# A change to a kernel

A Trainium2 kernel in raw Bass. Each change is traced through the code before it is run; then its result is given, and at the end why.

## The inputs

From the reference program:

~~~python
D_MODEL = 2048
BATCH = 1
SEQ = 256
DEPTH = 1
HEAD_DIM = 128
N_MIX_HEADS = D_MODEL // HEAD_DIM
A_HEADS = N_MIX_HEADS // 4
B_HEADS = (N_MIX_HEADS - A_HEADS) // 2
C_HEADS = N_MIX_HEADS - A_HEADS - B_HEADS
A_DK = HEAD_DIM
A_DV = HEAD_DIM
A_W = A_HEADS * A_DK
B_W = B_HEADS * HEAD_DIM
C_W = C_HEADS * HEAD_DIM
MIX_W = A_W + B_W + C_W
IN_SPLITS = [A_W, A_W, A_W, A_W, B_W, B_W, B_W, B_HEADS, C_W, C_W, C_W]
IN_COLS = sum(IN_SPLITS)
A_CHUNK = 64
B_Q_BLOCK = 128
C_BLOCK = 256
C_TOPK = 3
C_Q_BLOCK = 64
D_FF = 5632
CONV_W = 3
PLE_DIM = 256
EPS = 1e-6
TINY = 1e-30
NEG = -1e30
MIX_WIDTH = D_MODEL
BLOCK = 128
SWA_HEADS = 16
SWA_KV_HEADS = 2
SWA_HEAD_DIM = 64
SWA_GROUP = SWA_HEADS // SWA_KV_HEADS
WINDOW = 128
REL_BUCKETS = 32
REL_MAX_DIST = 128
MLA_HEADS = 8
MLA_Q_RANK = 384
MLA_KV_RANK = 128
MLA_NOPE_DIM = 128
MLA_ROPE_DIM = 64
MLA_V_DIM = 128
MLA_QK_DIM = MLA_NOPE_DIM + MLA_ROPE_DIM
ROPE_THETA = 10000.0
D_FF_2 = 4 * D_MODEL
OFF_SWA_Q = 0
def setup_inputs(seed=0):
    out = dict(first_inputs(seed))
    for name, value in second_inputs(seed + 1).items():
        if name != "x":
            out[name + "_2"] = value
    return out
def setup_inputs(seed=0):
    import zlib
    import numpy as np
    out = dict(_drawn_inputs(seed))
    spreads = {}
    factors = {'attn_norm': 3.946,
     'fox_bf': 4.395,
     'hgrn_onorm': 8.0,
     'fox_qnorm': 8.0,
     'fox_knorm': 8.0,
     'moba_qnorm': 8.0,
     'moba_knorm': 8.0,
     'ffn_norm': 4.233,
     'conv_b': 8.0,
     'ple_norm': 64.0,
     'b_mod_2': 5.096,
     'attn_norm_g_2': 8.0,
     'swa_sinks_2': 200.0,
     'rel_bias_2': 12.301,
     'mla_q_norm_g_2': 31.587,
     'mla_kv_norm_g_2': 38.469,
     'mlp_norm_g_2': 22.836,
     'final_norm_g_2': 21.845}
    for name, (base, spread) in spreads.items():
        noise = np.random.default_rng([zlib.crc32(name.encode()), seed]).standard_normal(out[name].shape)
        drawn = base * np.exp(spread * noise) if base else spread * noise
        out[name] = __import__('jax').numpy.asarray(drawn.astype(out[name].dtype))
    for name, factor in factors.items():
        out[name] = (out[name] * factor).astype(out[name].dtype)
    return out
~~~

## The kernel

This version passes the check below. Parts that the changes do not touch are left out, as marked.

~~~python
from contextlib import ExitStack
import numpy as np
import concourse.bass as bass
from concourse import mybir
F32 = mybir.dt.float32
F32R = mybir.dt.float32r
ACT = mybir.ActivationFunctionType
ALU = mybir.AluOpType
AX = mybir.AxisListType
P = 128
T = 256
DM = 2048
KB = DM // P
# ... lines 14 to 27 left out
CH = 8
# ... lines 29 to 43 left out
NMOD = 2 * 6 * KB
# ... lines 45 to 47 left out
for _name, _k in (("attn", 16), ("ffn", 16), ("ple", 16), ("attn2", 16), ("mlp2", 16),
                  ("fq", 1), ("fk", 1), ("mq", 1), ("mk", 1), ("onorm", 1), ("lb", 4),
                  ("qn", 3), ("kvn", 1), ("bf", 1), ("sink", 16), ("eps", 1), ("bmod", 96), ("conv", 4 * (D_FF // P))):
# ... lines 51 to 62 left out
        before = dict(self.n)
# ... lines 64 to 85 left out
def build(nc, a):
    ctx = ExitStack()
    with ctx:
# ... lines 89 to 121 left out
        modp = at("modp", [P, NMOD], 186.25)
# ... lines 123 to 173 left out
        hs2 = [at("hs2a", [P, CH, 2, T], 128, F32R), at("hs2b", [P, CH, 2, T], 64, F32R)]
# ... lines 175 to 188 left out
        tap_col = lambda n, j, i: par[:, COLS["conv"][0] + 4 * (CH * n + j) + i:COLS["conv"][0] + 4 * (CH * n + j) + i + 1]
# ... lines 190 to 196 left out
        s_modu, s_mod = sem("mod_used"), sem("mod_ready")
# ... lines 198 to 232 left out
        s_xT, s_xtok, s_xa, s_last = map(sem, ("x_transposed", "x_by_token", "x_summed", "first_tokens_done"))
# ... lines 234 to 261 left out
            if kind == "full":
                return [(0, [(t, 8 * h + t) for t in range(8)], h == 0, h == 1)]
            if kind == "eight":
                return [(h, [(t, t) for t in range(8)], True, True)]
            if kind == "quad":
                return [(2 * h + b, [(4 * b + k, k) for k in range(4)], True, True) for b in range(2)]
            raise ValueError(kind)
        NBLK = {"full": 1, "eight": 2, "quad": 4}
        XPAIR = [xs[:, k, :, :] for k in range(KB)]
        XFFN = XPAIR[0:8] + [xc[:, k, :, :] for k in range(8)]
        XP = [px[:, k, :, :] for k in range(2)]
        XD = [xd[:, k, :, :] for k in range(KB)]
        XOF = {"attn": XPAIR, "ffn": XFFN, "ple": XPAIR, "attn2": XD, "mlp2": XD}
        SPLIT_COLS = {U_A + U_B - 1: (32, 64), FIRST["in2"][0] + U_IN2 - 1: (64, P)}
        XLAT = [xlat[:, k, :, :] for k in range(4)]
        XMIX = {"out": [xm[:, k, :, :] for k in range(KB // 2)] + XPAIR[8:16], "out2": XPAIR[8:16] + XPAIR[0:8]}
        SCALED = {"B": 3 * A_H, "C": 3 * A_H + 2 * B_H + 1}
        SCALED["out"] = SCALED["C"] + 2 * C_H
        SCALED["pleg"] = SCALED["out"] + 2 * (D_FF // P)
        SCALED["in2"] = SCALED["pleg"] + U_PLEG
        SCALED["ffn2"] = SCALED["in2"] + U_IN2
        hpairs = lambda buf, n=CH: [buf[:, j, :, :] for j in range(n)]
        EARLY_SUMS = 2
        FIRST_BLOCKS, ENTRY_SUMS = 4, {5: (0, 1), 6: (2,), 7: (3,)}
        MOD_UNIT = 5
        JOB_LAG = 3
        LEVELS = LVL + [128]
        FOX_V, FOX_J, MOBA_N = 7, 13, 2 * U_C - 9
        MIX_AT = 29
        HN_BANK = (4, 5, 7, 6)
        MOBA_J = 1
        REL_AT, VT_AT, LAT, SWA_EARLY = 24, 8, 21, 8
        MLA_J = 2
        SQ_EIGHT, SQ_QUAD, SQ_PLE = 5, 3, 10
        SUMS = lambda n: n + 3 if n else 0
        summed_to = lambda n, i=0: sqs[:, n % 2, :] if n else sqs[:, i, :]
        MERGES = lambda n: 3 * (n - 1) if n else 0
# ... lines 299 to 306 stand in the diff
        SWA_STEP = [9, 10, 12, 13, 15, 16, 18, 19, 24, 25, 27, 28, 30, 31, 33, 34, 35, 36, 37]
        swa_steps = lambda i: [s for s, at_half in enumerate(SWA_STEP) if at_half == i]
        mla_steps = lambda i: share(MLA_H + JOB_LAG, i, MLA_J, 2 * U_OUT - 1)
        out_taken = lambda steps, i: [j - JOB_LAG for j in steps(i) if j >= JOB_LAG]
        qt = lambda t: slice(t * P, (t + 1) * P)
        into = lambda j: strip[:, 2 * B_H - 1 - j:2 * B_H - 1 - j + P]
        spread = lambda j: pick[:, j:j + 1].to_broadcast([P, P])
        low_rows = lambda n: slice(32, 32 + n)
        acc_cols = lambda t, first, n: acc[t][first // 1024][:, first % 1024:first % 1024 + n]
        part = lambda t: slice(P * t, P * (2 * t + 1))
        keys = lambda t: P * (t + 1)
        TOK = {}
        for first, n, tile in ((8, A_H, vtok), (U_A + 2 * B_H, B_H, vfox), (U_A + U_B + 2 * C_H, C_H, vmoba)):
            for k in range(4):
                TOK[first + k] = (tile, 0, 512, k, 4)
            for k in range(n - 4):
                TOK[first + 4 + k] = (tile, 512, T, k, 2)
        TOK_BANKS = {512: 2, T: 1}
        assert all(n in (4, 6) for n in (A_H, B_H, C_H))
        def fox_job(h):
            return dict(scores=lambda t: [(sec[:, S0 + h, qt(t)], sec[:, S0 + B_H + h, 0:keys(t)]),
                                          (spread(h), fkey[:, 0:keys(t)])],
                        bias=causal, scale=1.0, slope=None, sink=None, row=lambda t: fqt[:, B_H * t + h:B_H * t + h + 1],
                        v=[vfox[:, q, h * P:(h + 1) * P] for q in range(2)], rows=slice(0, P), out=mix[:, A_H + h, :])
        def moba_job(h):
            return dict(scores=lambda t: [(sec[:, S1 + h, qt(t)], sec[:, S1 + C_H + h, 0:keys(t)])],
                        bias=dist, scale=None, slope=SLOPES[h], sink=None,
                        v=[vmoba[:, q, h * P:(h + 1) * P] for q in range(2)], rows=slice(0, P), out=mix[:, A_H + B_H + h, :])
        SWA_V, SWA_K, SWA_Q, CQ, CKV, KR = 0, (1, U_IN2), (2, 3, 4, 5, 10, 11, 12, 13), 6, 9, 14
        KR_HALF, KEY_ROWS = (KR, U_IN2), (slice(0, MLA_R), slice(MLA_R, P))
        QN, QR, KN, VN = 0, 8, 12, 20
        LATENT_BANKS = [2 if key else 1 for key in KEY_HALVES]
        FIRST_KEY = KEY_HALVES.index(1)
        _dst = [iter([lat[:, o + q:o + q + 2, :].rearrange("p a t -> p (a t)") for o, n in parts for q in range(0, n, 2)])
                for parts in (((QR, 4), (QN, 8)), ((VN, 8), (KN, 8)))]
        assert 168 == 148 + VN
# ... lines 343 to 402 left out
        def _(pool):
# ... lines 404 to 411 left out
            with pool.Fori(0, POOL_MODS // MOD_SLOTS - 1) as i:
                for n in range(MOD_SLOTS):
                    pool.wait_ge(s_modu, i * MOD_SLOTS + n + 1)
# ... lines 415 to 417 left out
            def mod_loads(m0, m1):
                for m in range(m0, m1):
                    pool.wait_ge(s_modu, m - MOD_SLOTS + 1)
# ... lines 421 to 436 left out
            mod_loads(POOL_MODS + 2 * MOD_SLOTS, NMOD)
# ... lines 438 to 445 left out
        def _(pe):
# ... lines 447 to 480 left out
            def unit(kind, src, xwait=None, between=None, joined=False, split=False, paired=False):
                if paired:
# ... lines 483 to 485 left out
                for half in range(2):
# ... lines 487 to 489 left out
                    pe.wait_ge(s_split if joined or split else s_round, c.val("h", hh + 1))
                    hi, lo = wh[:, hh % HS, :], wl[:, hh % HS, :]
                    for bi, tiles, first, last in gemm_blocks(kind, half):
# ... lines 493 to 495 left out
                        for n, (t, k) in enumerate(tiles):
# ... lines 497 to 501 left out
                            if split:
                                N = xh.shape[-1]
                                if joined:
# ... lines 505 to 508 left out
                            elif joined:
# ... lines 510 to 515 left out
                        if not joined and not split:
# ... lines 517 to 523 left out
            def token_unit(u, between):
                tile, at_col, width, e, of = TOK[u]
                ks = 1024 // width
                for half in range(2):
# ... lines 528 to 533 left out
                    for n in range(ks):
                        k = ks * (2 * e + half) + n
                        xh, xl = XPAIR[k][:, 0, :], XPAIR[k][:, 1, :]
# ... lines 537 to 637 left out
            def first_blocks():
                for h in range(2 * FIRST_BLOCKS):
# ... lines 640 to 646 left out
                    for g in range(2):
                        low = []
                        for k in range(4 * g, 4 * g + 4):
                            pair = XPAIR[8 * q + k]
# ... lines 651 to 667 left out
                        for k in low:
                            m = nc.tensor.matmul(PS[t][:, 0:T], lo[:, k * P:(k + 1) * P], XPAIR[k][:, 0, :], start=False, stop=False)
# ... lines 670 to 674 left out
            def projection(u, between):
                if u in TOK:
                    token_unit(u, between)
                else:
                    unit("full", XPAIR, between=between, split=u in SPLIT_COLS)
# ... lines 680 to 703 left out
            def eights(name, src, between):
                for u in range(U_OUT):
                    unit("eight", src[0:8], XS[name] if u == 0 else None, lambda q: between(2 * u + q))
                for u in range(U_OUT):
                    unit("eight", src[8:16], XS[name] + 8 if u == 0 else None, paired=0 < u < U_OUT - 2)
# ... lines 709 to 737 left out
            def x_by_token(i):
# ... lines 739 to 754 left out
            def ups(src, n=CH, name=None, late_sums=None, joined=False, paired=True, between=None):
                for j in range(n):
                    unit("full", src, XS[name] if name and j == 0 else None, joined=joined, paired=paired,
                         between=between and (lambda q: between(2 * j + q)))
                    if j == 1 and late_sums is not None:
                        square_sums(late_sums)
            ups(XFFN, name="ffn", late_sums=N_FFN, paired=False)
            ups(XFFN)
            for _ in range(NC1 - 1):
                ups(XFFN)
                down(hs)
                ups(XFFN)
            ups(XFFN, CH_LAST)
            down(hs)
            ups(XFFN, CH_LAST, paired=False, between=sums_back)
# ... lines 770 to 788 left out
            for u in range(KB // 4):
                unit("quad", hpairs(hs, CH_LAST), joined=True)
# ... lines 791 to 794 left out
            for u in range(U_PLEG):
                unit("full", XPAIR, XS["ple"] if u == 0 else None, lambda q: pleg(2 * u + q),
                     paired=u > 1 and u != REL_AT // 2)
# ... lines 798 to 824 left out
            for u in range(U_IN2):
                unit("full", XD, XS["attn2"] if u == 0 else None, lambda q: swa(2 * u + q), True, u == KR)
# ... lines 827 to 840 left out
                            m = nc.tensor.matmul(PS[4][:, k * T:(k + 1) * T], perm[:, o:o + P], ROPE[0], start=True, stop=True)
                        m.then_inc(s_pm, 1)
                    else:
                        nc.tensor.matmul(PS[4 + r % 2][:, 0:T], perm[:, 0:P], ROPE[r], start=True, stop=True).then_inc(s_pm, 1)
                if n == FIRST_KEY:
                    pe.wait_ge(s_cl, 4)
                hh, b, nb = c.n["h"], c.n["b"], LATENT_BANKS[n]
                pe.wait_ge(s_split, hh + 1)
                src = XLAT[3:4] if KEY_HALVES[n] else XLAT[0:3]
                for q in range(nb):
                    pe.wait_ge(s_evac, b + q - 3)
                    if n in VALUE_HALF:
                        out, xh, xl = PS[(b + q) % 4], src[0][:, 0, qt(q)], src[0][:, 1, qt(q)]
                        hi, lo = wh[:, hh % HS, 0:512], wl[:, hh % HS, 0:512]
                        nc.tensor.matmul(out[:, :], xh, hi, start=True, stop=False)
                        nc.tensor.matmul(out[:, :], xh, lo, start=False, stop=False)
                        m = nc.tensor.matmul(out[:, :], xl, hi, start=False, stop=True)
                        continue
                    for r in range(2):
                        out = PS[(b + q) % 4][:, r * T:(r + 1) * T]
                        for k, pair in enumerate(src):
                            t = (2 * q + r) * len(src) + k
                            hi, lo = wh[:, hh % HS, t * P:(t + 1) * P], wl[:, hh % HS, t * P:(t + 1) * P]
                            nc.tensor.matmul(out, hi, pair[:, 0, :], start=k == 0, stop=False)
                            nc.tensor.matmul(out, hi, pair[:, 1, :], start=False, stop=False)
                            m = nc.tensor.matmul(out, lo, pair[:, 0, :], start=False, stop=k == len(src) - 1)
                m.then_inc(s_used, 1)
                c.n["h"] += 1
                c.n["b"] += nb
            def mla(i):
                if i == MLA_J:
                    pe.wait_ge(s_evac, FIRST["out2"][1])
                for j in mla_steps(i):
                    if j == 0:
                        pe.wait_ge(s_kvr, len(ROPE))
                    job_step(J_MLA, mla_job, MLA_H, j)
# ... lines 877 to 884 stand in the diff
            down(hs2[0])
            down(hs2[1], last=True)
            assert c.n["h"] == 2 * UNITS and c.n["b"] == FIRST["end"][1]
        @block.scalar
        def _(act):
            c, SCALED_OF = Counts(act, h=0, b=0, t=0, g=0, y=0, k=0, a=0, u=0), []
            def rnd(h):
                if h < 2 * UNITS:
                    u = h // 2
                    if h == 0:
                        act.wait_ge(s_w0, 16)
                    elif h == 2:
                        act.wait_ge(s_w2, 16)
                    elif h in (1, 3):
                        act.wait_ge(s_raw[u], 16)
                    elif h % 2 == 0:
                        v = 16 * (u // RAW + 1)
                        act.wait_ge(s_raw[u % RAW], v + c.i * (c.per["h"] * 16 // (2 * RAW)) if c.per else v)
                    if h >= HS:
                        act.wait_ge(s_used, c.val("h", h - HS + 1))
                    nc.scalar.activation(wh[:, h % HS, :], raw[:, u % RAW, (h % 2) * 1024:(h % 2 + 1) * 1024],
                                         ACT.Copy).then_inc(s_round, 1)
            def step(after=None, between=None, first=None, late=None):
                for q in range(2):
                    if first and q == 0:
                        first()
                    rnd(c.n["h"] + LOOK)
                    c.n["h"] += 1
                    if after and q == 0:
                        after()
                    if late and q == 1:
                        late()
                    if between:
                        between(q)
            def half_copy(tmps):
                u = c.n["u"]
# ... lines 921 to 971 left out
            def hi_normed(ks):
                for k in ks:
                    act.wait_ge(s_yn, k + 1)
                    nc.scalar.activation(xs[:, k, 0, :], yn[:, k % 4, :], ACT.Identity, bias=SH2[:, k:k + 1]
                                         ).then_inc(s_yh, 1)
# ... lines 977 to 1153 left out
            def h_hi(buf, j):
                c.n["y"] += 1
                act.wait_ge(s_hy, c.val("y", c.n["y"]))
                nc.scalar.activation(buf[:, j, 0, :], yf[:, (c.n["y"] - 1) % 2, :], ACT.Copy).then_inc(s_hh, 1)
            def gates(n=CH, first=None, after=None, rooted=None):
                for j in range(n):
# ... lines 1160 to 1163 left out
                    elif rooted is not None and j == 2:
                        step(first=low_half, after=lambda: (root(rooted), tap(0, 2, 0)),
                             late=lambda: (tap(1, 1, 1), gelu(0), gelu(1)))
                    else:
                        step(first=low_half, after=lambda: tap(j - 1), late=lambda: gelu(j - 1))
            def ups(buf, n=CH, after=None, late=None, last=None):
                for j in range(n):
                    step(first=low_half if j or after else None, after=(lambda: h_hi(buf, j - 1)) if j else after,
                         late=last if last and j == n - 2 else None if j else late)
# ... lines 1173 to 1176 left out
            def downs(after, late):
                step(first=low_half, after=after, late=late)
# ... lines 1179 to 1181 left out
            ups(hs, after=lambda: tap(CH - 1), late=lambda: gelu(CH - 1))
            for _ in range(NC1 - 1):
                c.n["k"] += 1
                gates(first=low_half, after=lambda: h_hi(hs, CH - 1))
                downs(lambda: tap(CH - 1), lambda: gelu(CH - 1))
                ups(hs)
            c.n["k"] += 1
            gates(CH_LAST, low_half, lambda: h_hi(hs, CH - 1))
            downs(lambda: tap(CH_LAST - 1), lambda: gelu(CH_LAST - 1))
            ups(hs, CH_LAST, last=hi_p)
# ... lines 1192 to 1198 left out
            for n in range(2 * U_PLEP):
# ... lines 1200 to 1202 left out
                if n == 0:
                    h_hi(hs, CH_LAST - 1)
# ... lines 1205 to 1259 left out
                    act.wait_ge(s_qk, 2 + k // 3)
                    nc.scalar.activation(XLAT[k][:, 0, :], sec2[:, CQ + k, :], ACT.Copy).then_inc(s_ch, 1)
                for j in swa_steps(i):
                    job_step(J_SWA, swa_job, SWA_H, j)
                    k, r = divmod(j - JOB_LAG, 2)
                    if r and k >= 0:
                        act.wait_ge(s_oe, J_SWA + 2 * k + 2)
                        his("in2", XMIX["out2"][k:], [mix[:, k, :]])
                if i == LAT:
                    root_table()
                if i == LAT - 1:
                    act.wait_ge(s_evac, FIRST["in2"][1] + CKV + 1)
                    nc.scalar.activation(hsq4[:, :, :], sec2[:, CQ:CQ + 4, :], ACT.Square).then_inc(s_hsq, 1)
            for u in range(U_IN2):
                step((lambda: squares(N_ATTN2, 3), root_table, lambda: root(N_ATTN2))[u] if u < 3 else lambda: in2_bias(u - 1),
                     lambda q: swa(2 * u + q), late=(lambda: (in2_bias(0), in2_bias(1))) if u == 2 else None)
            for n in range(len(LATENT_BANKS)):
                rnd(c.n["h"] + LOOK)
                if n == 0:
                    in2_bias(U_IN2 - 1)
                else:
                    latent_take(n - 1)
                swa(2 * U_IN2 + n)
                c.n["h"] += 1
            latent_take(len(LATENT_BANKS) - 1)
            def mla(i):
                for j in mla_steps(i):
                    job_step(J_MLA, mla_job, MLA_H, j)
                for h in out_taken(mla_steps, i):
                    act.wait_ge(s_oe, J_MLA + h + 1)
                    his("out2", XMIX["out2"][8 + h:], [mix[:, 8 + h, :]])
            eights("out2", J_END, mla, N_MLP2, "mlp2", "mix2", lambda: shift_hi(1, SH2))
            def ups2(buf, first=None):
                for j in range(CH):
                    step((lambda: h_hi(buf, j - 1)) if j else first)
            def downs2(first, between=None):
                for u in range(KB // 2):
# ... lines 1297 to 1310 stand in the diff
                if i < 8:
                    g, t = divmod(i, 2)
                    act.wait_ge(s_xT, i + 1)
                    nc.scalar.activation(xt[:, t, 512 * g:512 * (g + 1)], PS[4 + i % 4][:, :], ACT.Copy).then_inc(s_xtok, 1)
            def token_squares(g, t):
                act.wait_ge(s_xa, 8 * (NC2 - 1) + 2 * g + t + 1)
                if g:
                    act.wait_ge(s_lsq, 2 * g + t - 1)
                nc.scalar.activation(sqt[:, t, :], xt[:, t, 512 * g:512 * (g + 1)], ACT.Square,
                                     accum_out=ssq[:, 4 * t + g:4 * t + g + 1]).then_inc(s_lsq, 1)
            def final(i):
                g, r = divmod(i - 5, 4)
                if g >= 0 and r < 2:
# ... lines 1324 to 1331 stand in the diff
            for t in range(2):
                token_squares(3, t)
                act.wait_ge(s_lsq, 7 + t)
                act.wait_ge(s_pre, 1)
                nc.scalar.activation(rcol[:, t:t + 1], ssq[:, 4 * t + 3:4 * t + 4], ACT.Sqrt, scale=1.0 / DM, bias=pre[:, t:t + 1]
                                     ).then_inc(s_rms, 1)
                act.wait_ge(s_rcol, t + 1)
                for q in range(2):
                    b = y[:, t, 512 * q:512 * (q + 1)]
                    nc.scalar.activation(b, b, ACT.Copy, scale=rcol[:, t:t + 1]).then_inc(s_fina, 1)
        @block.vector
        def _(dve):
            c = Counts(dve, h=0, b=0, c=0, m=0, g=0, y=0, l=0, t=0, k=0, a=0)
            def link(*ins):
                for i in ins:
                    i.then_inc(s_dch, 1)
                c.n["c"] += len(ins)
                dve.wait_ge(s_dch, c.val("c", c.n["c"]))
            def sub(h):
                if h < 2 * UNITS:
                    dve.wait_ge(s_round, c.val("h", h + 1))
                    if h // 2 in SPLIT_COLS:
                        o, e = SPLIT_COLS[h // 2]
                        high = wh[:, h % HS, :].rearrange("p (k c) -> p k c", c=P)[:, :, o:e]
                        full = raw[:, (h // 2) % RAW, (h % 2) * 1024:(h % 2 + 1) * 1024].rearrange("p (k c) -> p k c", c=P)
                        nc.vector.tensor_tensor(high, full[:, :, o:e], high.bitcast(F32), ALU.subtract).then_inc(s_split, 1)
                        return
                    nc.vector.tensor_tensor(wl[:, h % HS, :], raw[:, (h // 2) % RAW, (h % 2) * 1024:(h % 2 + 1) * 1024],
                                            wh[:, h % HS, :].bitcast(F32), ALU.subtract).then_inc(s_split, 1)
            def half(before=None, after=None, pre=None):
                if pre:
                    pre()
                if before:
                    dve.wait_ge(s_used, c.val("h", c.n["h"]))
                    before()
                sub(c.n["h"] + LOOK)
# ... lines 1368 to 1438 left out
            def mods(n):
                for j in range(n):
                    m = c.n["m"]
                    dve.wait_ge(s_modl[m % 2], 16 * (m // 2 + 1))
                    nc.vector.tensor_tensor_reduce(out=modraw[:, m % 2, :], in0=modraw[:, m % 2, :],
                                                   in1=cb[:, (m % 2) * 1024:(m % 2 + 1) * 1024],
                                                   scale=1.0, scalar=0.0, op0=ALU.mult, op1=ALU.add,
                                                   accum_out=modp[:, m:m + 1]).then_inc(s_modu, 1)
                    c.n["m"] += 1
            def fulls(n, ev, nmod=lambda j: 0, between=lambda i: None, late=0, jobs=lambda i: None, behind=False):
                for j in range(n):
                    if behind and j > late:
                        half(lambda: (ev(j - 1), jobs(2 * j)), after=lambda: between(2 * j))
                    else:
                        half((lambda: ev(j - 1)) if j > late else None, after=lambda: between(2 * j), pre=lambda: jobs(2 * j))
                    half((lambda: [ev(k) for k in range(late)]) if late and j == late else None,
                         after=lambda: (between(2 * j + 1), mods(nmod(j))), pre=lambda: jobs(2 * j + 1))
# ... lines 1456 to 1516 left out
            def normed_lo(ks):
                for k in ks:
                    lo(XS["mlp2n"] + k, XPAIR[k], yn[:, k % 4, :], SH2[:, k:k + 1])
# ... lines 1520 to 1716 left out
            fulls(U_A, keep_first, between=lambda i: (entry(i), hgrn(i)), late=3)
# ... lines 1718 to 1766 left out
            def gate_in(j):
                q = j % 2
                if c.n["g"] >= 2:
                    dve.wait_ge(s_conv, c.val("g", c.n["g"] - 1))
                take_scaled(hg[:, q, 2:T + 2], tk, rstd)
            def conv(j):
                q, g = j % 2, c.n["g"]
                w = lambda i: tap_col(c.n["k"], j, i)
                dve.wait_ge(s_tap, c.val("g", g + 1))
                link(nc.vector.scalar_tensor_tensor(cv[:, q, :], hg[:, q, 1:T + 1], w(1), cv[:, q, :], ALU.mult, ALU.add))
                nc.vector.scalar_tensor_tensor(cv[:, q, :], hg[:, q, 0:T], w(0), cv[:, q, :], ALU.mult, ALU.add).then_inc(s_conv, 1)
                c.n["g"] += 1
# ... lines 1779 to 1789 left out
            def h_lo(buf, j):
                l = c.n["l"]
                dve.wait_ge(s_hh, c.val("l", l + 1))
                nc.vector.tensor_tensor(buf[:, j, 1, :], yf[:, l % 2, :], buf[:, j, 0, :].bitcast(F32),
                                        ALU.subtract).then_inc(s_h, 1)
                c.n["l"] += 1
            def gates(n, first=None, lo_first=None, mod=lambda j: mods(1), rooted=None):
                def late():
                    rms_ready(rooted)
                    dve.wait_ge(s_used, c.n["h"])
                    for j in range(2):
                        gate_in(j)
                        conv(j)
                for j in range(n):
                    if rooted is not None and j in (1, 2):
                        half(after=late if j == 2 else None)
                    else:
                        half((lambda: gate_in(j - 1)) if j else first, after=(lambda: conv(j - 1)) if j else lo_first)
                    half(after=lambda: mod(j))
            def units(n, ev, first=None, lo_first=None, h_lo_of=None, mod=None, last=None, each=lambda i: None):
                for j in range(n):
                    half((lambda: ev(j - 1)) if j else first,
                         after=lambda: (h_lo_of(j - 1) if j and h_lo_of else lo_first() if lo_first and j == 0 else None,
                                        last() if last and j == n - 1 else None, each(2 * j)))
                    half(after=lambda: (mod(j) if mod else None, each(2 * j + 1)))
            def downs(first, lo_first=None, gate=None, mod=None, each=None):
                for i in range(KB):
                    half((lambda: add_blocks([i - 1], gate)) if i else first,
                         after=lo_first if i == 0 else (lambda: each(i)) if each else
                         ((lambda: mod(i // 2)) if mod and i % 2 else None))
            def lo_p():
                for k in range(2):
                    dve.wait_ge(s_yh, XS["p"] + k + 1)
                    nc.vector.tensor_tensor(XP[k][:, 1, :], pin[:, k, :], XP[k][:, 0, :].bitcast(F32), ALU.subtract
                                            ).then_inc(s_xs, 1)
            def last_down(gate=None):
                return lambda: add_blocks([KB - 1], gate)
            def sum_take(chunk, g, t):
                dst = acc_cols(t, 512 * g, 512)
                if chunk:
                    m = nc.vector.tensor_tensor(dst, bank()[:, :], dst, ALU.add)
                else:
                    m = nc.vector.tensor_copy(dst, bank()[:, :])
                m.then_inc(s_evac, 1)
            def token_downs(chunk, first, lo_first, mod):
                for i in range(2 * CH):
                    g, r = divmod(i, 4)
                    half((lambda: sum_take(chunk, g - 1, r)) if g and r < 2 else None if i else first,
                         after=lo_first if i == 0 else (lambda: mod(i // 2)) if i % 2 else None)
            def last_sums(chunk):
                return lambda: [sum_take(chunk, 3, t) for t in range(2)]
            def sums_to_x(m):
                dve.wait_ge(s_accT, m + 1)
                b = x[:, 2 * m:2 * m + 2, :].rearrange("p a t -> p (a t)")
                nc.vector.tensor_tensor(b, PS[4 + m % 4][:, :], b, ALU.add).then_inc(s_accx, 1)
            def next_taps():
                c.n["k"] += 1
            link(nc.vector.memset(hg[:, :, 0:2], 0.0))
            one_mod = lambda j: mods(1)
            gates(CH, rooted=N_FFN)
            units(CH, product, first=lambda: gate_in(CH - 1), lo_first=lambda: conv(CH - 1), h_lo_of=lambda j: h_lo(hs, j),
                  mod=one_mod)
# ... lines 1852 to 1858 stand in the diff
            units(CH_LAST, product, first=last_sums(NC1 - 1), h_lo_of=lambda j: h_lo(hs, j), mod=one_mod, last=lo_p,
                  each=sums_to_x)
            for n in range(2 * U_PLEP):
                half(None if n else (lambda: product(CH_LAST - 1)), after=(lambda: mods(1)) if n else (lambda: h_lo(hs, CH_LAST - 1)))
                c.n["b"] += 2
            dve.wait_ge(s_evac, FIRST["down1"][1])
            dve.wait_ge(s_accx, KB // 2)
            def summed(i):
                lo_x("ple", (2 * i - 2, 2 * i - 1))
                early_adds(N_PLE, i, SQ_QUAD + 1, 2)
            for i in range(KB // 2):
                half((lambda: add_joined((2 * i - 2, 2 * i - 1))) if i else None, after=(lambda: summed(i)) if i else None)
            tail(lambda: add_joined((KB - 2, KB - 1)))
            lo_x("ple", (KB - 2, KB - 1))
            square_adds(N_PLE, 2)
            def ple_in(j):
                take_scaled(yf[:, j % 2, :], tk, rstd)
            def ple_add(j):
                dve.wait_ge(s_ps, j + 1)
                link(nc.vector.tensor_tensor(up[:, j % 2, :], yf[:, j % 2, :], mix[:, j, :], ALU.mult))
                nc.vector.tensor_tensor(x[:, j, :], x[:, j, :], up[:, j % 2, :], ALU.add).then_inc(s_pled, 1)
            def mod_parts(n0, n1, done=None):
                part = modp[:, 2 * n0 * KB:2 * n1 * KB].rearrange("p (n a) -> p n a", a=2)
                m = mod[:, n0 * KB:n1 * KB]
                link(nc.vector.tensor_tensor(m, part[:, :, 0], part[:, :, 1], ALU.add))
                i = nc.vector.tensor_tensor(m, m, cols("bmod")[:, n0 * KB:n1 * KB], ALU.add)
                if done is None:
                    link(i)
                else:
                    i.then_inc(done, 1)
            def gained(n, scale, weight):
                g = gmod[:, n * KB:(n + 1) * KB]
                link(nc.vector.tensor_scalar(g, scale, 1.0, None, ALU.add))
                nc.vector.tensor_tensor(g, g, weight, ALU.mult).then_inc(s_mod, 1)
                dve.wait_ge(s_mod, n + 1)
            rest = NMOD - LATE_MODS - c.n["m"]
            assert rest >= 0 and NMOD - LATE_MODS >= 10 * KB
            def ple_first(j):
                mods(len(share(rest, j, 0, U_PLEG)))
                if j == 0:
                    square_adds(N_PLE, 3)
                if j == 1:
                    dve.wait_ge(s_modu, 4 * KB)
                    mod_parts(0, 2)
                    gained(0, SC1, cols("attn2"))
                if j == 5:
                    dve.wait_ge(s_modu, 10 * KB)
# ... lines 1906 to 1924 left out
            def swa(i):
# ... lines 1926 to 1953 left out
                if i in (2, 3):
                    mods(1)
# ... lines 1956 to 1960 left out
            fulls(U_IN2, lambda j: take_rstd("in2", j, rstd_b), between=swa, late=2, jobs=swa_jobs, behind=True)
# ... lines 1962 to 1980 left out
                            nc.vector.tensor_tensor(sec2[rows, k, :], rtmp[rows, 0, :], rtmp[rows, 1, :], ALU.add)
                        nc.vector.memset(sec2[KEY_ROWS[1], KR, :], 0.0).then_inc(s_kvr, 1)
            for n in range(len(LATENT_BANKS)):
                half(lambda: (latent_take(n - 1) if n else None, swa_jobs(2 * U_IN2 + n)),
                     after=lambda: (swa(2 * U_IN2 + n), rope(n - ROPE_AT)))
                c.n["b"] += LATENT_BANKS[n]
            tail(lambda: latent_take(len(LATENT_BANKS) - 1))
            def mla_jobs(i):
                for j in mla_steps(i):
                    if j == 0:
                        dve.wait_ge(s_kvr, len(ROPE))
                    job_step(J_MLA, mla_job, MLA_H, j)
            def mla(i):
                mods(i % 2)
                for h in out_taken(mla_steps, i - 1):
                    lo(XS["mix2"] + 8 + h, XMIX["out2"][8 + h], mix[:, 8 + h, :])
            dve.wait_ge(s_evac, FIRST["out2"][1])
            eights("out2", J_END, mla, mla_jobs, N_MLP2, "mlp2", G1, lambda: shift_lo(1, SH2))
            def relu2(j):
                y = c.n["y"]
                dve.wait_ge(s_hy, c.val("y", y - 1))
                take(up[:, j % 2, :])
                dve.wait_ge(s_evac, c.val("b", c.n["b"]))
                dve.wait_ge(s_h, c.val("y", y - 1))
                nc.vector.scalar_tensor_tensor(yf[:, y % 2, :], up[:, j % 2, :], 0.0, up[:, j % 2, :],
                                               ALU.max, ALU.mult).then_inc(s_hy, 1)
                c.n["y"] += 1
            def relu_in(n):
                take_rstd("ffn2", n, rstd)
                c.n["y"] += 1
            def first_half(n):
                if n == 2:
                    link(nc.vector.memset(rstd[:, T:T + 2], 1.0))
                    rms_ready(N_MLP2)
                if n == 3:
                    h_lo(hs2[0], 0)
# ... lines 2017 to 2033 stand in the diff
                    dve.wait_ge(s_xtok, n + 1)
                if n == 0:
                    dve.wait_ge(s_g2r, 16)
                nc.vector.tensor_tensor(gated[:, n % 2, :], bank()[:, :], g2row[:, cols_g], ALU.mult).then_inc(s_evac, 1)
                dve.wait_ge(s_evac, c.n["b"])
                nc.vector.tensor_tensor(xt[:, t, cols_g], xt[:, t, cols_g], gated[:, n % 2, :], ALU.add).then_inc(s_xa, 1)
            def weighted(g, t):
                n, cols_g = 8 * (NC2 - 1) + 2 * g + t, slice(512 * g, 512 * (g + 1))
                if n == 8 * (NC2 - 1):
                    dve.wait_ge(s_finr, 16)
                dve.wait_ge(s_xa, n + 1)
                nc.vector.tensor_tensor(y[:, t, cols_g], xt[:, t, cols_g], finrow[:, cols_g], ALU.mult).then_inc(s_yx, 1)
            def last_sums(chunk):
                return lambda: [sum_step(chunk, 3, t) for t in range(2)]
            def downs2(chunk, first, lo_first=None, each=lambda i: None):
                for i in range(2 * CH):
                    g, r = divmod(i, 4)
                    half((lambda: sum_step(chunk, g - 1, r)) if g and r < 2 else None if i else first,
                         after=lambda: (lo_first() if i == 0 and lo_first else None, each(i)))
            def final(i):
                g, r = divmod(i, 4)
                if g and r < 2:
                    weighted(g - 1, r)
                if i == 2 * CH - 1:
                    dve.wait_ge(s_lsq, 6)
# ... lines 2059 to 2065 stand in the diff
            downs2(NC2 - 1, last_sums(NC2 - 2), each=final)
            for t in range(2):
                if t == 0:
                    dve.wait_ge(s_last, 1)
                else:
                    dve.wait_ge(s_used, 2 * UNITS)
                sum_step(NC2 - 1, 3, t)
                weighted(3, t)
                dve.wait_ge(s_rms, N_FINAL + t + 1)
                nc.vector.reciprocal(rcol[:, t:t + 1], rcol[:, t:t + 1]).then_inc(s_rcol, 1)
                dve.wait_ge(s_rcol, t + 1)
                for q in range(2, 4):
                    b = y[:, t, 512 * q:512 * (q + 1)]
                    nc.vector.tensor_scalar(b, b, rcol[:, t:t + 1], None, ALU.mult).then_inc(s_find, 1)
_OUT = "out_0_dram"
def kernel(**inputs):
    import concourse.bacc as bacc
    from concourse.bass_utils import run_bass_kernel_spmd as run
    i = {k: np.asarray(v) for k, v in inputs.items()}
    f32 = np.float32
    def feature_major(m):
        return np.ascontiguousarray(m.T.reshape(-1, P, m.shape[0]).transpose(1, 0, 2))
    def tiles(m):
        k, n = m.shape
        return m.reshape(k // P, P, n // P, P).transpose(2, 1, 0, 3)
    w = np.zeros((UNITS, P, 2, 8, P), f32)
    at = [0]
    def put(t, per_half):
        b, _, k, _ = t.shape
        if per_half == 0:
            w[at[0]:at[0] + b] = t.reshape(b, P, 2, 8, P)
            at[0] += b
        else:
            t = t.reshape(b // (2 * per_half), 2, per_half, P, k, P).transpose(0, 3, 1, 2, 4, 5)
            n = t.shape[0]
            w[at[0]:at[0] + n, :, :, 0:per_half * k] = t.reshape(n, P, 2, per_half * k, P)
# ... lines 2102 to 2104 left out
        for first, nb in ((0, 4), (4, t.shape[2] - 4)):
# ... lines 2106 to 2112 left out
        for first in range(0, t.shape[2], 4):
# ... lines 2114 to 2159 left out
    first = at[0] - U_UQ - U_UKV
# ... lines 2161 to 2187 left out
    par[:, COLS["conv"][0]:] = taps.transpose(2, 1, 0).reshape(P, -1)
# ... lines 2189 to 2211 left out
    arrays = {
        "w": w.reshape(UNITS, P, 2048),
        "wmod": np.ascontiguousarray(i["w_mod_2"][0].T).reshape(6 * KB, P, 2, 1024).transpose(0, 2, 1, 3).reshape(NMOD, P, 1024),
# ... lines 2215 to 2229 left out
~~~

## The check

Each version is built for the chip and then run in the instruction-level simulator with its race detector on. The run must end, and the outputs must be finite and agree with the reference within bounds. A version can fail by a data race, a semaphore race, a deadlock, NaN or inf, wrong values, a read of memory that it has not written, or a refusal by the build. The simulator fills memory that was never written with NaN and refuses most reads of bytes that still belong to an earlier tile. The race detector takes semaphore waits and drains, with what follows from them, as order. Queue order serves between TensorE's matmuls and transposes, except in the row-tile case below; on another engine it does not order a compute instruction's write after an earlier compute instruction's read, whatever the distance. It also counts as data races, when nothing orders them, two engines on one PSUM bank and 32-partition quadrant, reads included; two matmuls from different row tiles of one tiling mode into one bank and quadrant; and two Pool instructions in which different Q7 cores both read or both write the same 16 partitions, the cores being counted from each operand's start partition. A wait on an engine's compute instruction covers its earlier compute instructions. Most reads of SBUF or PSUM bytes last written under another tensor's name are refused, padding included.

## Change 1, to the kernel above

~~~diff
--- before.py
+++ after.py
@@ -299,8 +299,8 @@
         def share(n, i, first, end):
             i, m = i - first, end - first
             return range(n * i // m, n * (i + 1) // m) if 0 <= i < m else ()
-        normed_in = lambda u: share(KB, u, 3, 14)
-        LATE_MODS = 18
+        normed_in = lambda u: share(KB, u, 2, CH)
+        LATE_MODS = 10
         POOL_MODS = NMOD - LATE_MODS
         fox_steps = lambda i: share(B_H + JOB_LAG, i, FOX_J, MOBA_N)
         moba_steps = lambda i: share(C_H + JOB_LAG, i, MOBA_J, 2 * U_OUT - 1)
@@ -877,8 +877,8 @@
             eights("mix2", XMIX["out2"], mla)
             pe.wait_ge(s_sh, 4)
             ups(XD, name="mlp2", late_sums=N_MLP2, joined=True, paired=False)
-            ups(XD, joined=True, paired=False)
             pe.wait_ge(s_xs, XS["mlp2n"] + KB)
+            ups(XPAIR)
             for n in range(NC2 - 2):
                 down(hs2[n % 2], x_by_token if n == 0 else lambda i: None)
                 ups(XPAIR)
@@ -1297,14 +1297,12 @@
                     step(None if u else first, between=between and (lambda q: between(2 * u + q)))
             def relu2(n):
                 y, u = c.n["y"], up[:, n % 2, :]
-                if n == CH:
-                    act.wait_ge(s_modu, NMOD)
                 add_bias("ffn2", n, u, ACT.Relu)
                 act.wait_ge(s_evac, FIRST["ffn2"][1] + n + 1)
                 act.wait_ge(s_h, y - 1)
                 nc.scalar.activation(yf[:, y % 2, :], u, ACT.Square).then_inc(s_hy, 1)
-                h_hi(hs2[n // CH], n % CH)
-            for n in range(2 * CH):
+                h_hi(hs2[0], n)
+            for n in range(CH):
                 step((lambda: root(N_MLP2)) if n == 2 else (lambda: relu2(n - 1)) if n > 2 else None,
                      late=(lambda: (relu2(0), relu2(1))) if n == 2 else lambda: hi_normed(normed_in(n)))
             def x_by_token(i):
@@ -1324,8 +1322,10 @@
                     token_squares(g, r)
                 if i == 2 * CH - 1:
                     root_table()
+            act.wait_ge(s_modu, NMOD)
+            ups2(hs2[1], lambda: relu2(CH - 1))
             for n in range(NC2 - 2):
-                downs2((lambda: h_hi(hs2[(n + 1) % 2], CH - 1)) if n else lambda: relu2(2 * CH - 1), x_by_token if n == 0 else None)
+                downs2(lambda: h_hi(hs2[(n + 1) % 2], CH - 1), x_by_token if n == 0 else None)
                 ups2(hs2[n % 2])
             downs2(lambda: h_hi(hs2[1], CH - 1))
             downs2(None, final)
@@ -1852,7 +1852,7 @@
             for chunk in range(NC1 - 1):
                 gates(CH, first=lambda: product(CH - 1), lo_first=lambda: (h_lo(hs, CH - 1), next_taps()),
                       mod=lambda j: mods(1 + (j == 4)))
-                token_downs(chunk, lambda: gate_in(CH - 1), lambda: conv(CH - 1), lambda j: mods(1 + (j == 4)))
+                token_downs(chunk, lambda: gate_in(CH - 1), lambda: conv(CH - 1), lambda j: mods(1 + (j in (2, 4, 6))))
                 units(CH, product, first=last_sums(chunk), h_lo_of=lambda j: h_lo(hs, j), mod=lambda j: mods(1 + (j in (1, 5))))
             gates(CH_LAST, first=lambda: product(CH - 1), lo_first=lambda: (h_lo(hs, CH - 1), next_taps()))
             token_downs(NC1 - 1, lambda: gate_in(CH_LAST - 1), lambda: conv(CH_LAST - 1), one_mod)
@@ -2017,17 +2017,16 @@
                     h_lo(hs2[0], 1)
                 normed(normed_in(n))
             def second_half(n):
-                if n < CH:
-                    mods(1)
-                if n == CH:
+                if n == 1:
                     dve.wait_ge(s_modu, NMOD)
                     mod_parts(5, 6, s_g2)
                 if n >= 3:
-                    h_lo(hs2[(n - 1) // CH], (n - 1) % CH)
-                normed_lo(normed_in(n - 1))
-            for n in range(2 * CH):
+                    h_lo(hs2[0], n - 1)
+                normed_lo(normed_in(n))
+            for n in range(CH):
                 half((lambda: relu_in(n - 1)) if n > 2 else None, after=lambda: first_half(n))
                 half((lambda: (relu_in(0), relu_in(1))) if n == 2 else None, after=lambda: second_half(n))
+            units(CH, relu2, first=lambda: relu_in(CH - 1), lo_first=lambda: h_lo(hs2[0], CH - 1), h_lo_of=lambda j: h_lo(hs2[1], j))
             def sum_step(chunk, g, t):
                 n, cols_g = 8 * chunk + 2 * g + t, slice(512 * g, 512 * (g + 1))
                 if chunk == 0:
@@ -2059,7 +2058,7 @@
                     link(nc.vector.tensor_reduce(pre, ssq.rearrange("p (t g) -> p t g", g=4)[:, :, 0:3], AX.X, ALU.add))
                     nc.vector.tensor_scalar(pre, pre, 1.0 / DM, col("eps"), ALU.mult, ALU.add).then_inc(s_pre, 1)
             for n in range(NC2 - 2):
-                downs2(n, (lambda: relu2(CH - 1)) if n else lambda: relu_in(2 * CH - 1),
+                downs2(n, lambda: relu2(CH - 1),
                        lo_first=lambda: h_lo(hs2[(n + 1) % 2], CH - 1))
                 units(CH, relu2, first=last_sums(n), h_lo_of=lambda j: h_lo(hs2[n % 2], j))
             downs2(NC2 - 2, lambda: relu2(CH - 1), lo_first=lambda: h_lo(hs2[1], CH - 1))
~~~

### Trace

1. The diff, hunk by hunk:
- `normed_in` goes from `share(KB, u, 3, 14)` to `share(KB, u, 2, CH)`. `LATE_MODS` goes from 18 to 10, so `POOL_MODS` goes from 174 to 182. This touches `yn`, `xs`, `s_yn`, `s_yh`, `s_xs`, `s_modu`.
- PE: the second group of mlp2 units reads `XPAIR` as a plain paired group, after the wait for `XS["mlp2n"] + KB`.
- ACT: the first loop shrinks from `2 * CH` to `CH` steps and writes only `hs2[0]`. The `s_modu` wait leaves `relu2`.
- ACT: `act.wait_ge(s_modu, NMOD)` is placed before `ups2(hs2[1], ...)`, and the first `downs2` loses its special case.
- DVE: `token_downs` carries more `mods`.
- DVE: `second_half` loses `mods(1)`, tests `n == 1`, and calls `normed_lo(normed_in(n))`. The loop is `CH` long, followed by `units(CH, relu2, ...)` for `hs2[1]`.
- DVE: the first `downs2` starts with `relu2(CH - 1)` throughout.

2. Does the count of modulation products still reach `NMOD` = 192? `second_half` loses 8 calls of `mods(1)`. The `token_downs` lambda was `1 + (j == 4)` and is now `1 + (j in (2, 4, 6))`. With `i` from 0 to 15, `mod` runs at odd `i`, so `j` takes 0 to 7, and each chunk gains 2. D_FF / P is 44 blocks. With CH = 8 that is five full chunks plus four blocks, so NC1 - 1 is 4 and the gain is 8. The total is kept. `rest = NMOD - LATE_MODS - c.n["m"]` changes by +8 - 8 = 0, so the assertion has the same left side. `NMOD - LATE_MODS` = 182, at least 160.

3. Does the Pool loop stay behind the right point? DVE takes slot `m % 2`, so MOD_SLOTS is 2 by the matching ring. The Fori bound goes from 86 to 90. DVE already stands at m = `POOL_MODS` when the `ple_first` shares begin in both versions, since `rest` is 0 there. The Pool loop therefore leaves at the same program point. The remaining 10 are the two in `swa` (`i in (2, 3)`) and those from `mods(i % 2)` in `mla`; the old 18 minus the removed 8 gives 10. `dve.wait_ge(s_modu, NMOD)` at `n == 1` thus has its producers before it. Closed by that arithmetic; the Pool lines between are left out.

4. The new share of normalised blocks. `share(16, u, 2, 8)` has m = 6:
- u = 2: range(0, 2)
- u = 3: range(2, 5)
- u = 4: range(5, 8)
- u = 5: range(8, 10)
- u = 6: range(10, 13)
- u = 7: range(13, 16)

All 16 blocks are covered, and u = 0 and 1 are empty. The old form started at u = 3, so u = 2 was empty.

5. DVE at n = 2. `first_half(2)` computes the rstd (`rms_ready(N_MLP2)`), then falls to `normed(normed_in(n))`, which produces blocks 0 and 1 into `yn`. The second half does `(relu_in(0), relu_in(1))`, the next `sub`, then `second_half(2)`. That one now runs `normed_lo(normed_in(2))`, i.e. `lo(XS["mlp2n"] + 0, XPAIR[0], yn[:, 0, :], ...)` and the same for k = 1. These need `xs[:, 0, 0, :]` and `xs[:, 1, 0, :]`, the high halves that ACT writes.

6. Who writes those high halves? The ACT function is `hi_normed(ks)`: `act.wait_ge(s_yn, k + 1)`, an activation into `xs[:, k, 0, :]`, `then_inc(s_yh, 1)`. In this loop its caller is
`late=(lambda: (relu2(0), relu2(1))) if n == 2 else lambda: hi_normed(normed_in(n))`.
- n = 0, 1: `hi_normed(())`, nothing.
- n = 2: `late` is the tuple of two `relu2` calls. `hi_normed(normed_in(2))` is not part of it. The other argument at n = 2 is `lambda: root(N_MLP2)`.
- n = 3: `hi_normed(range(2, 5))`, starting with `act.wait_ge(s_yn, 3)`.
- n = 7: `hi_normed(range(13, 16))`.

Blocks 0 and 1 are never given to `hi_normed`. ACT adds 14 to `s_yh` here, not 16. Under the old share this branch lost nothing, because `normed_in(2)` was empty.

7. Is there another place that could supply the missing two? The following ACT code is `ups2(hs2[1], lambda: relu2(CH - 1))`, whose steps call only `h_hi` and `relu2`. The later `downs2` calls give `h_hi`, `x_by_token` and `final`. None writes `xs[:, 0, 0, :]` or raises `s_yh`. The earlier `shift_hi(1, SH2)` in `eights` belongs to the joined `XD` input and comes before the rstd exists.

8. What does DVE wait for? The body of `lo` is left out. Its first argument is a running index, and the printed sibling `lo_p` shows the protocol: `dve.wait_ge(s_yh, XS["p"] + k + 1)` followed by a subtraction with `then_inc(s_xs, 1)`. By that protocol `lo` for k = 0 waits for `s_yh` at `XS["mlp2n"] + 1`.

The two queues then stand as follows. DVE sits in `second_half(2)` needing one more `s_yh`. ACT finishes `relu2(0)` and `relu2(1)`, enters step 3, and its next `s_yh` increment is for k = 2, behind `act.wait_ge(s_yn, 3)`. The third `s_yn` increment comes from `normed(range(2, 5))` in DVE's `first_half(3)`, which is after `second_half(2)` on the same queue. Each waits on the other. ACT and DVE queues are strict FIFO by the Trainium skill's PSUM page, so neither can pass its wait.

9. Could some slack hide the cycle? Even if DVE ran ahead, the last block needs 16 increments and only 14 exist, so `lo` for k = 14 and 15 cannot pass. PE then stays at `pe.wait_ge(s_xs, XS["mlp2n"] + KB)`. No schedule supplies the two missing increments.

10. Remaining places, briefly. ACT `relu2` writes `hs2[0]` for n = 0 to 7 and `ups2` writes `hs2[1]`. The bias in `add_bias("ffn2", ...)` is not used for the second group; its shift is in `XPAIR` through `SH2`. DVE's `relu_in` for n = 7 is done in `units(first=...)`, and `h_lo(hs2[0], 7)` in `lo_first`. In `second_half`, `h_lo(hs2[0], n - 1)` at n = 3 covers block 2, with blocks 0 and 1 in `first_half(3)`. The `y` counter advances once per block on both engines. These pair up.

11. Weighing. The modulation counts and the `hs2` hand-over agree. The fault is the `n == 2` branch on ACT, which drops `hi_normed` for blocks 0 and 1 now that the share starts at 2. It is certain on every schedule and comes before any use of the new `XPAIR` units. The forecast is a hang: DVE waits on `s_yh`, ACT on `s_yn`, and PE behind them. One unseen line is the wait inside `lo`; without it the fault would appear as unordered or stale high halves instead.

Verdict before the run: it deadlocks (chance of passing: 2 in 100).

### Result

The version deadlocked.

~~~text
DeadlockException: Deadlock detected!
simulate(): machine quiescent with 43 timeline(s) still parked — deadlock:
  core 0 I-10713: parked on SemWait { wait: SyncWait { sync_type: semaphore, id: 105, ant_name: Some("lo_ready"), wait_mode: sem_ge_imm, wait_value: Some(520), wait_reg: None }, receive_overhead_ns: 29 }
  core 0 I-107
~~~

## Trying a fix

Steps 6 to 9 found this fault: ACT drops `hi_normed` at `n == 2`. The printed wait, `lo_ready` (id 105) at 520, is likely PE's on `s_split` for a half that DVE never reaches. The message is cut there, so the DVE and ACT waits are not shown.

~~~diff
--- before.py
+++ after.py
@@ -1305,5 +1305,5 @@
             for n in range(CH):
                 step((lambda: root(N_MLP2)) if n == 2 else (lambda: relu2(n - 1)) if n > 2 else None,
-                     late=(lambda: (relu2(0), relu2(1))) if n == 2 else lambda: hi_normed(normed_in(n)))
+                     late=(lambda: (relu2(0), relu2(1), hi_normed(normed_in(n)))) if n == 2 else lambda: hi_normed(normed_in(n)))
             def x_by_token(i):
                 if i < 8:
~~~

ACT now rounds blocks 0 and 1 after `relu2(0)` and `relu2(1)`, whose inputs DVE supplies before `second_half(2)`. All 16 increments of `s_yh` exist, and DVE has written both `yn` blocks earlier in step 2, so no cycle remains. The risk is an overlap or a modulation count in left-out lines that the deadlock hid. The printed counts and the hand-over of `hs2` agree, so a pass is likely. Chance of passing: 86 in 100.

The patched version passed the check.

The pass confirms that the added `hi_normed(normed_in(n))` at `n == 2` ends the deadlock; the patched version was not run on a chip. The patch cures the fault and gives up no printed part of the change. That the printed 520 is PE's wait on `s_split` remains a guess at left-out lines. The hunks passed together, so none is proven alone. The printed code shows no other place to mend.

## Why change 1 failed

The deciding rule comes from the code: a wait for a count passes only if that many increments are made. Before the change, `share(KB, u, 3, 14)` was empty at n = 2, so the special case in `late` left out no block.

At n = 2 the `s_yn` waits of the added call are met by `first_half(2)`. A chip would hang too (not run), as the Trainium skill's page "Debugging Trainium Hangs" says of unsatisfiable waits.

The trace in hindsight. The forecast was right, by the real cause. Step 6 decided it: at n = 2 the `late` tuple leaves out blocks 0 and 1.

False in step 11: "ACT on `s_yn`". In `step`, `after` runs at q = 0 and `late` at q = 1, so in step 3 `relu2(2)` comes before `hi_normed(range(2, 5))`. It waits for `FIRST["ffn2"][1] + 3` on `s_evac`, which by the printed calls needs `relu_in(2)`, a DVE call after `second_half(2)`; the bodies of `add_bias` and `take_rstd` are left out. ACT never reaches `act.wait_ge(s_yn, 3)`.

Step 8 rested on the unprinted body of `lo`, read from `lo_p`; the deadlock and the one-line repair support that reading. Step 3 left the Pool lines open; the patched version keeps those counts and passes, which settles that doubt for this check.

To carry over. When a work-sharing range is moved to start earlier, evaluate it at every special-cased iteration on each engine, and check that a conditional such as `if n == 2 ... else` does not replace the call that now has work there.
